# A change to a kernel

A Trainium2 kernel in Tile. Each change is traced through the code before it is run; then its result is given, and at the end why.

## The reference

~~~python
import math
import jax, jax.numpy as jnp
from jax import lax
import numpy as np
D_MODEL = 1024
BATCH = 1
SEQ = 1024
DEPTH = 1
PLE_DIM = 256
MIX_WIDTH = D_MODEL
ATTN_WIDTH = MIX_WIDTH // 2
SGU_WIDTH = MIX_WIDTH - ATTN_WIDTH
HEAD_DIM = 64
N_ATTN_HEADS = ATTN_WIDTH // HEAD_DIM
N_SGU_GROUPS = 4
SGU_GROUP_DIM = SGU_WIDTH // N_SGU_GROUPS
SGU_CHUNK = 128
DILATION_PAIRS = ((128, 1), (512, 4), (2048, 16))
QBLK = 128
D_FF = ((8 * D_MODEL + 3 * 256 - 1) // (3 * 256)) * 256
PROJ_COLS = 3 * ATTN_WIDTH + 2 * SGU_WIDTH
EPS = 1e-6
NEG = -1e30
kernel_name = "hybrid_dilated_attn_gmlp_block"
def rmsnorm(x, g):
    xf = x.astype(jnp.float32)
    y = xf * lax.rsqrt(jnp.mean(xf * xf, axis=-1, keepdims=True) + EPS)
    return (y * g.astype(jnp.float32)).astype(x.dtype)
def layernorm(x, g, b):
    xf = x.astype(jnp.float32)
    mu = jnp.mean(xf, axis=-1, keepdims=True)
    xc = xf - mu
    y = xc * lax.rsqrt(jnp.mean(xc * xc, axis=-1, keepdims=True) + EPS)
    return (y * g.astype(jnp.float32) + b.astype(jnp.float32)).astype(x.dtype)
def dilated_branch(q, k, v, slopes, window, dilation):
    B, H, S, hd = q.shape
    span = dilation * QBLK
    s_pad = -(-S // span) * span
    M = s_pad // dilation
    nb = M // QBLK
    n_steps = window // dilation
    pad = ((0, 0), (0, 0), (0, s_pad - S), (0, 0))
    def to_blocks(t):
        t = jnp.pad(t, pad).reshape(B, H, M, dilation, hd).transpose(0, 1, 3, 2, 4)
        return t.reshape(B, H, dilation, nb, QBLK, hd)
    def with_prev(t):
        prev = jnp.pad(t, ((0, 0), (0, 0), (0, 0), (1, 0), (0, 0), (0, 0)))[:, :, :, :-1]
        return jnp.concatenate([prev, t], axis=-2)
    qb = to_blocks(q)
    kc = with_prev(to_blocks(k))
    vc = with_prev(to_blocks(v))
    s = jnp.einsum('bhrnqc,bhrnkc->bhrnqk', qb, kc)
    qi = jnp.arange(QBLK)[:, None]
    ki = jnp.arange(2 * QBLK)[None, :]
    steps = QBLK + qi - ki
    blk = jnp.arange(nb)[:, None, None]
    valid = (steps >= 0) & (steps <= n_steps) & (blk * QBLK - QBLK + ki >= 0)
    dist = (jnp.clip(steps, 0, None) * dilation).astype(jnp.float32)
    bias = -slopes[:, None, None] * dist[None]
    s = s + bias[None, :, None, None]
    s = jnp.where(valid[None, None, None], s, NEG)
    mx = jnp.max(s, axis=-1, keepdims=True)
    e = jnp.exp(s - mx)
    den = jnp.sum(e, axis=-1)
    o = jnp.einsum('bhrnqk,bhrnkc->bhrnqc', e, vc) / den[..., None]
    lse = mx[..., 0] + jnp.log(den)
    o = o.reshape(B, H, dilation, M, hd).transpose(0, 1, 3, 2, 4).reshape(B, H, s_pad, hd)[:, :, :S]
    lse = lse.reshape(B, H, dilation, M).transpose(0, 1, 3, 2).reshape(B, H, s_pad)[:, :, :S]
    return o, lse
def dilated_attention(q, k, v):
    B, S, _ = q.shape
    dtype = q.dtype
    def heads(t):
        return t.reshape(B, S, N_ATTN_HEADS, HEAD_DIM).transpose(0, 2, 1, 3).astype(jnp.float32)
    qh = heads(q) * (HEAD_DIM ** -0.5)
    kh, vh = heads(k), heads(v)
    slopes = 2.0 ** (-8.0 * (jnp.arange(N_ATTN_HEADS, dtype=jnp.float32) + 1.0) / N_ATTN_HEADS)
    outs, lses = [], []
    for window, dilation in DILATION_PAIRS:
        o, l = dilated_branch(qh, kh, vh, slopes, window, dilation)
        outs.append(o)
        lses.append(l)
    w = jax.nn.softmax(jnp.stack(lses, axis=0), axis=0)
    out = jnp.sum(w[..., None] * jnp.stack(outs, axis=0), axis=0)
    return out.transpose(0, 2, 1, 3).reshape(B, S, ATTN_WIDTH).astype(dtype)
def spatial_gating(u, z, ln_g, ln_b, w_s, b_s):
    B, S, _ = u.shape
    nc = S // SGU_CHUNK
    u = jax.nn.gelu(u).reshape(B, S, N_SGU_GROUPS, SGU_GROUP_DIM)
    z = jax.nn.gelu(z).reshape(B, S, N_SGU_GROUPS, SGU_GROUP_DIM)
    z = layernorm(z, ln_g, ln_b)
    zc = z.reshape(B, nc, SGU_CHUNK, N_SGU_GROUPS, SGU_GROUP_DIM)
    causal = jnp.tril(jnp.ones((SGU_CHUNK, SGU_CHUNK), dtype=w_s.dtype))
    wm = w_s * causal[None]
    mixed = jnp.einsum('gij,bnjgc->bnigc', wm, zc) + b_s.T[None, None, :, :, None]
    out = u * mixed.reshape(B, S, N_SGU_GROUPS, SGU_GROUP_DIM)
    return out.reshape(B, S, SGU_WIDTH)
def setup_inputs(seed: int = 0) -> dict:
    key = jax.random.key(seed)
    ks = jax.random.split(key, 20)
    f32 = jnp.float32
    def nrm(k, shape, scale):
        return jax.random.normal(k, shape, f32) * scale
    def gain(k, shape):
        return 1.0 + 0.05 * jax.random.normal(k, shape, f32)
    L = DEPTH
    return {
        "x": jax.random.normal(ks[0], (BATCH, SEQ, D_MODEL), f32),
        "p": jax.random.normal(ks[1], (DEPTH, BATCH, SEQ, PLE_DIM), f32),
        "ln_pre_mix": gain(ks[2], (L, D_MODEL)),
        "w_in": nrm(ks[3], (L, D_MODEL, PROJ_COLS), D_MODEL ** -0.5),
        "sgu_ln_g": gain(ks[4], (L, SGU_GROUP_DIM)),
        "sgu_ln_b": nrm(ks[5], (L, SGU_GROUP_DIM), 0.02),
        "w_spatial": nrm(ks[6], (L, N_SGU_GROUPS, SGU_CHUNK, SGU_CHUNK), SGU_CHUNK ** -0.5),
        "b_spatial": gain(ks[7], (L, N_SGU_GROUPS, SGU_CHUNK)),
        "attn_out_norm": gain(ks[8], (L, ATTN_WIDTH)),
        "sgu_out_norm": gain(ks[9], (L, SGU_WIDTH)),
        "w_out": nrm(ks[10], (L, MIX_WIDTH, D_MODEL), MIX_WIDTH ** -0.5),
        "ln_post_mix": gain(ks[11], (L, D_MODEL)),
        "ln_pre_ffn": gain(ks[12], (L, D_MODEL)),
        "w_gate_up": nrm(ks[13], (L, D_MODEL, 2 * D_FF), D_MODEL ** -0.5),
        "w_down": nrm(ks[14], (L, D_FF, D_MODEL), D_FF ** -0.5),
        "ln_post_ffn": gain(ks[15], (L, D_MODEL)),
        "w_pe_gate": nrm(ks[16], (L, D_MODEL, D_MODEL), D_MODEL ** -0.5),
        "b_pe_gate": nrm(ks[17], (L, D_MODEL), 0.02),
        "w_pe_proj": nrm(ks[18], (L, PLE_DIM, D_MODEL), PLE_DIM ** -0.5),
    }
def reference(x, p, ln_pre_mix, w_in, sgu_ln_g, sgu_ln_b, w_spatial, b_spatial,
              attn_out_norm, sgu_out_norm, w_out, ln_post_mix, ln_pre_ffn, w_gate_up,
              w_down, ln_post_ffn, w_pe_gate, b_pe_gate, w_pe_proj):
    h = x
    splits = [ATTN_WIDTH, 2 * ATTN_WIDTH, 3 * ATTN_WIDTH, 3 * ATTN_WIDTH + SGU_WIDTH]
    for i in range(DEPTH):
        a = rmsnorm(h, ln_pre_mix[i])
        proj = a @ w_in[i]
        q, k, v, u, z = jnp.split(proj, splits, axis=-1)
        attn = dilated_attention(q, k, v)
        sgu = spatial_gating(u, z, sgu_ln_g[i], sgu_ln_b[i], w_spatial[i], b_spatial[i])
        groups = jnp.concatenate([rmsnorm(attn, attn_out_norm[i]),
                                  rmsnorm(sgu, sgu_out_norm[i])], axis=-1)
        mixed = groups @ w_out[i]
        h = h + rmsnorm(mixed, ln_post_mix[i])
        f = rmsnorm(h, ln_pre_ffn[i])
        g, up = jnp.split(f @ w_gate_up[i], 2, axis=-1)
        y = (jax.nn.silu(g) * up) @ w_down[i]
        h = h + rmsnorm(y, ln_post_ffn[i])
        gate = jax.nn.sigmoid(h @ w_pe_gate[i] + b_pe_gate[i])
        h = h + gate * (p[i] @ w_pe_proj[i])
    return h
_drawn_inputs = setup_inputs
def setup_inputs(seed=0):
    import zlib
    import numpy as np
    out = dict(_drawn_inputs(seed))
    spreads = {}
    factors = {'sgu_ln_g': 15.116, 'sgu_ln_b': 30.38, 'b_pe_gate': 29.152, 'b_spatial': 4.555}
    for name, (base, spread) in spreads.items():
        noise = np.random.default_rng([zlib.crc32(name.encode()), seed]).standard_normal(out[name].shape)
        drawn = base * np.exp(spread * noise) if base else spread * noise
        out[name] = __import__('jax').numpy.asarray(drawn.astype(out[name].dtype))
    for name, factor in factors.items():
        out[name] = (out[name] * factor).astype(out[name].dtype)
    return out
~~~

## The kernel

This version passes the check below. Parts that the changes do not touch are left out, as marked.

~~~python
import bisect
import heapq
from contextlib import ExitStack
import numpy as np
import concourse.bass as bass
import concourse.tile as tile
from concourse import mybir
from concourse._compat import with_exitstack
F32 = mybir.dt.float32
F32R = mybir.dt.float32r
AF = mybir.ActivationFunctionType
ALU = mybir.AluOpType
PSUM = bass.MemoryType.PSUM
P = 128
S = 1024
D = 1024
NT = S // P
KT = D // P
H = 8
HD = 64
AW = 512
FF = 2816
NN = FF // P
NG = NN // 2
PLE = 256
EPS = 1e-6
NEG = -1e30
DILATIONS = ((128, 1), (512, 4), (2048, 16))
LO, HI = slice(0, 512), slice(512, 1024)
ADD, SUB, MUL = ALU.add, ALU.subtract, ALU.mult
class Buf:
    def __init__(self, kind, shape, dt, name, group):
        self.kind, self.shape, self.dt, self.name, self.group = kind, shape, dt, name, group
        n = int(np.prod(shape[1:]))
        self.unit = n if kind == "P" else max(1, n // 64)
        self.idx = np.arange(n).reshape(shape[1:])
        self.seen, self.real, self.left, self.born, self.last, self.slot = [], None, 0, None, None, None
        self.until, self.ahead = 0.0, 0
class Ref:
    def __init__(self, buf, path, idx, parts, dt):
        self.buf, self.path, self.idx, self.parts, self.dt = buf, path, idx, parts, dt
    def __getitem__(self, key):
        key = key if isinstance(key, tuple) else (key,)
        a, b, _ = key[0].indices(self.parts[1] - self.parts[0])
        parts = (self.parts[0] + a, self.parts[0] + b)
        return Ref(self.buf, self.path + (lambda v: v[key],), self.idx[key[1:]], parts, self.dt)
    def then(self, f, idx=None, dt=None):
        return Ref(self.buf, self.path + (f,), self.idx if idx is None else idx, self.parts, dt or self.dt)
    def f32(self):
        return self.then(lambda v: v.bitcast(F32), dt=F32)
    def split(self, n):
        idx = self.idx.reshape(-1, n)
        return self.then(lambda v: v.rearrange("p (k n) -> p k n", n=n), idx)
    def flat(self):
        return self.then(lambda v: v.rearrange("p a b -> p (a b)"), self.idx.reshape(-1))
    def over(self, k):
        return self.then(lambda v: v.unsqueeze(1).to_broadcast([P, k, v.shape[-1]]))
    def along(self, n):
        return self.then(lambda v: v.unsqueeze(2).to_broadcast([P, v.shape[-1], n]))
    def ap(self):
        v = self.buf.real
        for f in self.path:
            v = f(v)
        return v
    def mask(self):
        m = 0
        for i in np.unique(self.idx // self.buf.unit):
            m |= 1 << int(i)
        q = 0
        for i in range(self.parts[0] // 32, (self.parts[1] + 31) // 32):
            q |= 1 << i
        return m, q
    @property
    def psum(self):
        return self.buf.kind == "P"
    @property
    def n(self):
        return self.idx.size
# ... lines 79 to 81 left out
LATENCY = {"tensor": 0.06, "vector": 0.04, "scalar": 0.04, "gpsimd": 0.09, "sync": 0.12}
TABLES = {AF.Exp: 1, AF.Gelu_apprx_tanh: 2, AF.Silu: 3, AF.Sigmoid: 4}
class Graph:
    CAP = {"M": 47, "S": 14, "T": 28, "P": 8}
    BYTES = {"M": 4096, "S": 2048, "T": 32}
    MARGIN = 0.25
    WINDOW = 400
    LOOK = {"tensor": 80, "vector": 40, "scalar": 40, "gpsimd": 20, "sync": 12}
    def __init__(self):
        self.ops, self.all, self.uid, self.limits, self.rank = [], [], 0, {}, 0
    def buf(self, kind, shape, dt=F32, group=None):
        self.uid += 1
        b = Buf(kind, list(shape), dt, f"{kind.lower()}_{self.uid}", group)
        return Ref(b, (), b.idx, (0, shape[0]), dt)
    def call(self, engine, what, *args, after=(), **kw):
        o = Op()
        o.i, o.what, o.args, o.kw = len(self.ops), what, args, kw
        o.engines = (engine,) if isinstance(engine, str) else engine
        refs = [v for v in args if isinstance(v, Ref)]
        outs = [kw[k] for k in ("out", "accum_out") if isinstance(kw.get(k), Ref)]
        if "out" not in kw and refs and isinstance(args[0], Ref):
            outs.insert(0, refs.pop(0))
        ins = refs + [v for k, v in kw.items() if isinstance(v, Ref) and k not in ("out", "accum_out")]
        return self.add(o, outs, ins, after)
    def add(self, o, outs, ins, after):
        deps = {id(x): x for x in after}
        o.new = []
# ... lines 109 to 135 left out
    def price(self, o, outs, ins):
        o.cost, o.port, o.table, o.bytes, o.sure = {}, {}, None, 0, 0.0
        n = max([v.n for v in outs[:1] + ins[:1]])
        for e in o.engines:
# ... lines 140 to 178 left out
            o.cost[e], o.port[e] = (busy, done), port
    def order(self):
        ops = self.ops
        n = len(ops)
        for o in ops:
            o.waits = len(o.deps)
            for d in o.deps:
                d.users.append(o)
# ... lines 187 to 195 left out
        group = {}
        engines = ("tensor", "vector", "scalar", "gpsimd", "sync")
        at = dict.fromkeys(engines, 0.0)
# ... lines 199 to 248 left out
        for o in ops:
            o.start = None
            if not o.waits:
                release(o)
        left = n
        while left:
# ... lines 255 to 264 left out
            for e in engines:
                if at[e] > now + 1e-9 or not waiting[e]:
                    continue
                o = pick(e, now)
# ... lines 269 to 307 left out
                for u in o.users:
                    u.waits -= 1
                    if not u.waits:
                        release(u)
                heapq.heappush(events, at[e])
                heapq.heappush(events, now + 0.02)
        return sorted(ops, key=lambda o: (o.start, o.i))
    def issue(self, tc, ctx):
        nc = tc.nc
        pools = {}
        for k in self.CAP:
            space = {"space": PSUM} if k == "P" else {}
            pools[k] = ctx.enter_context(tc.tile_pool(name=f"pool_{k.lower()}", bufs=1, **space))
        fixed = ctx.enter_context(tc.tile_pool(name="fixed", bufs=1))
        for b in self.all:
            if b.kind == "C":
                b.real = fixed.tile(b.shape, b.dt, name=b.name)
            elif b.kind == "D":
                b.real = tc.dram_tile(b.shape, b.dt, name=b.name)
        for o in self.order():
            for b in o.new:
                b.real = pools[b.kind].tile(b.shape, b.dt, tag=f"{b.kind.lower()}{b.slot}", name=b.name)
            real = lambda v: v.ap() if isinstance(v, Ref) else v
            getattr(getattr(nc, o.engine), o.what)(
                *[real(v) for v in o.args], **{k: real(v) for k, v in o.kw.items()}
            )
@with_exitstack
def hybrid_block(ctx: ExitStack, tc, a, out):
    G = Graph()
    def M(dt=F32, shape=(P, 1024), group=None):
        return G.buf("M", shape, dt, group)
    def SM(dt=F32, shape=(P, 512), group=None):
        return G.buf("S", shape, dt, group)
    def PB(shape=(P, 512), group=None):
        return G.buf("P", shape, F32, group)
    def T1(n=1):
        return G.buf("T", (P, 8))[:, :n]
    def C(shape):
        return G.buf("C", shape)
    def DR(shape):
        return G.buf("D", shape)
    def pe(what, *args, **kw):
        return G.call("tensor", what, *args, **kw)
    def dve(what, **kw):
        return G.call("vector", what, **kw)
    def load(dst, src, rate=1.0):
        o = G.call("sync", "dma_start", dst, src)
        o.bytes /= rate
        return o
    def tt(dst, x, y, op=ADD, engines="vector"):
        return G.call(engines, "tensor_tensor", out=dst, in0=x, in1=y, op=op)
    def copy(dst, src):
        return G.call("scalar", "copy", dst, src)
    def act(dst, src, f, **kw):
        return G.call("scalar", "activation", dst, src, f, **kw)
    def split(hi, lo, x, engines="vector"):
        copy(hi, x)
        tt(lo, x, hi.f32(), SUB, engines)
    EITHER = ("vector", "gpsimd")
    AFTER = {}
    w_in, w_out, w_gu, w_dn = (a[n][0] for n in ("w_in", "w_out", "w_gate_up", "w_down"))
    w_pg, w_pp = a["w_pe_gate"][0], a["w_pe_proj"][0]
    def rows(w, k0, nk, c0, ncol):
        return w[k0 * P : (k0 + nk) * P, c0 : c0 + ncol].rearrange("(k p) n -> p k n", p=P)
    def piece_a(w, c0, kk):
        return (512, [rows(w, 4 * kk + 2 * i, 2, c0, 512) for i in range(2)])
    def piece_2(w, c0, c1):
        return (256, [[rows(w, 4 * i, 4, c, P) for c in (c0, c1)] for i in range(2)])
    def piece_r(w, k0):
        return (1024, [rows(w, k0 + i, 1, 0, 1024) for i in range(2)])
    def load_raw(piece, group="raw"):
        n, parts = piece
        raws = []
# ... lines 381 to 389 left out
        return raws
    def split_raw(raws, n, engines="vector", gains=None):
        got = []
        for raw in raws:
# ... lines 394 to 404 left out
    def weights(piece, gains=None):
        return split_raw(load_raw(piece), piece[0], "vector", gains)
    ident, mhalf = C([P, P]), C([P, 8])
    G.call("vector", "memset", mhalf, -0.5)
    def bcast(dst, src):
        load(dst, src.partition_broadcast(P), 0.55)
    def rstd_from(ssq, n, count):
        r, r2 = T1(n), T1(n)
        G.call("gpsimd", "tensor_scalar", out=r, in0=ssq, scalar1=1.0 / count, scalar2=EPS, op0=MUL, op1=ADD)
        tt(r2, r, mhalf[:, :n], ALU.pow, "gpsimd")
        return r2
    def sumsq(x, junk):
        acc = T1()
        act(junk, x, AF.Square, accum_out=acc)
        return acc
    def norm_apply(dst, x, rstd, g):
        dve("scalar_tensor_tensor", out=dst, in0=x, scalar=rstd, in1=g, op0=MUL, op1=MUL)
    def transposed(src, n, group=None):
        ps = PB((P, n, P), group)
        for j in range(n):
            pe("transpose", ps[:, j, :], src[:, j * P : (j + 1) * P], ident)
        return ps
    def mm3(ps, l, r, first, last, **kw):
        pe("matmul", ps, l[0], r[0], start=first, stop=False, **kw)
        pe("matmul", ps, l[0], r[1], start=False, stop=False, **kw)
        pe("matmul", ps, l[1], r[0], start=False, stop=last, **kw)
    def gemm(ps, terms):
        for i, (l, r) in enumerate(terms):
            mm3(ps, l, r, i == 0, i == len(terms) - 1)
        return ps
    def run(gen):
        for _ in gen:
            pass
    class Feat:
        def __init__(self):
            self.t, self.half = {}, {}
        def put(self, key, t, src):
            if key not in self.t:
                self.t[key] = [tuple(M(F32R, (P, 2, 512)) for _ in range(2)) for _ in range(2)]
            c = slice((t % 4) * P, (t % 4 + 1) * P)
            for i in range(2):
                copy(self.t[key][i][0][:, :, c], src[:, 2 * i : 2 * i + 2, :])
            for i in range(2):
                hi, lo = self.t[key][i]
                tt(lo[:, :, c], src[:, 2 * i : 2 * i + 2, :], hi[:, :, c].f32(), SUB)
        def tok(self, key, t, k):
            c = slice((t % 4) * P, (t % 4 + 1) * P)
            return tuple(x[:, k % 2, c] for x in self.t[key][k // 2])
        def wide(self, key, k):
            return tuple(x[:, k % 2, :] for x in self.t[key][k // 2])
        def first(self, t, halves):
            if t % 2 == 0:
                self.half[t] = [M(F32, (P, 2, 512)) for _ in range(2)]
            for j, v in enumerate(halves):
                ps = transposed(v, 4)
                copy(self.half[t // 2 * 2][j][:, t % 2], ps.flat())
                self.put(1 + j, t, ps)
# ... lines 462 to 474 left out
    def winograd_b(q, b, tmp):
        if q == 6:
            tt(b(0, 1), b(1, 1), b(0, 1), SUB)
            tt(b(0, 0), b(0, 1), b(0, 0))
        if q == 5:
            tt(tmp, b(1, 1), b(0, 0), SUB)
            tt(b(1, 0), b(1, 0), b(0, 0), SUB)
        return tmp if q == 5 else b(*{1: (0, 0), 2: (1, 0), 3: (1, 1), 4: (1, 0), 6: (0, 0), 7: (0, 1)}[q])
    ORDER = (1, 2, 6, 5, 7, 3, 4)
# ... lines 484 to 489 left out
    def x_load(t):
        xts[t] = M()
        load(xts[t], x[t * P : (t + 1) * P, :])
# ... lines 493 to 502 left out
        ps = PB()
        pe("matmul", ps, ones, g_raw[:, cs], start=True, stop=True)
        G.call("vector", "tensor_copy", g_pre[:, cs], ps)
    A = Feat()
    def x_chain(t):
        xt, xn = xts.pop(t), [SM(), SM()]
        rstd = rstd_from(sumsq(xt, M()), 1, D)
        for v, cs in zip(xn, (LO, HI)):
            norm_apply(v, xt[:, cs], rstd, g_pre[:, cs])
        (A.first if t < 4 else A.second)(t, xn)
    def v_out(t, terms):
        v = SM()
        copy(v, gemm(PB(), [(A.tok(q, t, k), w[k]) for q, w in terms for k in range(4)]))
        load(vd[t * P : (t + 1) * P], v)
# ... lines 517 to 547 left out
        ps = PB((P, 4, P))
# ... lines 549 to 555 left out
    def z_norm(z):
        mv = T1(8).split(2)
        for g in range(4):
            st = T1(6)
            dve("bn_stats", out=st, in_=z[:, g, :])
            dve("bn_aggr", out=mv[:, g, :], in_=st)
        rs = rstd_from(mv[:, :, 1], 4, 1.0)
        for g in range(4):
            dve("tensor_scalar", out=z[:, g, :], in0=z[:, g, :], scalar1=mv[:, g, 0:1], scalar2=rs[:, g : g + 1],
                op0=SUB, op1=MUL)
        tt(z, z, lng.over(4), MUL)
        tt(z, z, lnb.over(4), ADD)
    def mix(t, z, u):
        ps = PB((P, 4, P))
        for g in range(4):
            pe("matmul", ps[:, g, :], wmT[:, g, :], z[:, g, :], start=True, stop=True)
        for g in range(4):
            ug = u[:, g * P : (g + 1) * P]
            dve("scalar_tensor_tensor", out=ug, in0=ps[:, g, :], scalar=bsp[:, g : g + 1], in1=ug, op0=ADD, op1=MUL)
        load(sgud[t * P : (t + 1) * P], u)
    def in_products(c0, c1, mm):
        raws = {}
        for q in ORDER:
# ... lines 579 to 587 left out
            for k in range(4):
                tmp = SM() if q == 5 else None
                w = winograd_b(q, lambda j, c: raws[j, c][k // 2][:, k % 2 * 512 : k % 2 * 512 + 512], tmp)
                hl = M(F32R, (P, 2, 512), "whl")
                split(hl[:, 0], hl[:, 1], w)
                for i in range(4):
                    mm(q, banks[i], i, k, q in (1, 2, 5) and k == 0, k == 3, hl)
            yield q, banks
    zs, us = {}, {}
    def zu_mm(q, ps, i, k, first, last, hl):
        mm3(ps, A.tok(q, i, k), (hl[:, 0], hl[:, 1]), first, last, skip_group_check=True)
    def gelu(v, src):
        AFTER["gelu"] = act(v, src, AF.Gelu_apprx_tanh)
    for q, banks in in_products(2048, 1536, zu_mm):
        for i in range(4):
            if q in (1, 6, 5):
                v, t = {1: (zs, i), 6: (us, i), 5: (us, i + 4)}[q]
                v[t] = SM()
                copy(v[t], banks[i])
            elif q == 4:
                zs[i + 4] = SM()
                gelu(zs[i + 4], banks[i])
            else:
                v = {2: zs, 3: us}.get(q, us)[i + 4 * (q == 7)]
                tt(v, banks[i], v)
                gelu(v, v)
            if q in (2, 4):
                z_norm(zs[i + 4 * (q == 4)].split(P))
            if q in (3, 4):
                t = i + 4 * (q == 4)
                mix(t, zs.pop(t).split(P), us.pop(t))
    qf, kf = [M() for _ in range(4)], [M() for _ in range(4)]
    def qk_mm(q, ps, i, k, first, last, hl):
        cs = slice(i * P, (i + 1) * P)
        mm3(ps, (hl[:, 0, cs], hl[:, 1, cs]), A.wide(q, k), first, last, skip_group_check=True)
    for q, banks in in_products(0, AW, qk_mm):
        for i in range(4):
            dst = {1: qf[i][:, LO], 2: qf[i][:, LO], 6: kf[i][:, LO], 3: kf[i][:, LO],
                   5: kf[i][:, HI], 7: kf[i][:, HI], 4: qf[i][:, HI]}[q]
            if q in (1, 6, 5, 4):
                copy(dst, banks[i])
            else:
                tt(dst, banks[i], dst)
    qk = {}
    def prepare(pr):
        (qh, ql), (kh, kl) = hl = [(M(F32R), M(F32R)) for _ in range(2)]
        for cs in (LO, HI):
            G.call("scalar", "mul", qh[:, cs], qf[pr][:, cs], HD**-0.5)
            dve("scalar_tensor_tensor", out=ql[:, cs], in0=qf[pr][:, cs], scalar=HD**-0.5, in1=qh[:, cs].f32(),
                op0=MUL, op1=SUB)
            split(kh[:, cs], kl[:, cs], kf[pr][:, cs])
        top, bot = slice(0, HD), slice(HD, P)
        q1, k1, l1 = M(F32R), M(F32R), M(F32R)
        for dst, src in ((k1, kh), (l1, kl)):
            load(dst[bot].f32(), src[bot].f32(), 0.75)
            load(dst[top].f32(), src[bot].f32(), 0.75)
        load(q1[bot].f32(), qh[bot].f32(), 0.75)
        load(q1[top].f32(), ql[bot].f32(), 0.75)
        load(kh[bot].f32(), kh[top].f32(), 0.75)
        load(kl[bot].f32(), kl[top].f32(), 0.75)
        load(qh[bot].f32(), ql[top].f32(), 0.75)
        qk[pr] = ((qh, kh, kl), (q1, k1, l1))
    den, rden = C([P, H, NT]), C([P, H, NT])
    G.call("vector", "memset", den, 0.0)
    att = {}
    def unit(pr, hh, Pq, vhl, bias):
        h = 2 * pr + hh
        q2, k2, l2 = qk[pr][hh]
        es = []
        for i in (2 * Pq, 2 * Pq + 1):
            n = P * (i + 1)
            e = M() if Pq > 1 or not es else es[0][:, 512:]
            qs = slice(i * P, (i + 1) * P)
            prev = None
            for c0 in range(0, n, 512):
                c1 = min(n, c0 + 512)
                ps = PB(group="score")[:, : c1 - c0]
                pe("matmul", ps, q2[:, qs], k2[:, c0:c1], start=True, stop=False)
                pe("matmul", ps, q2[:, qs], l2[:, c0:c1], start=False, stop=True)
                m = T1()
                o = (7 - i) * P
                dve("tensor_tensor_reduce", out=e[:, c0:c1], in0=ps, in1=bias[:, o + c0 : o + c1], scale=-1.0,
                    scalar=3.0e38 if prev is None else prev, op0=ADD, op1=ALU.min, accum_out=m)
                prev = m
            AFTER["exp"] = act(e[:, :n], e[:, :n], AF.Exp, bias=prev, scale=-1.0,
                               accum_out=den[:, h, i : i + 1], after=[AFTER["gelu"]])
            es.append(e)
        nj = 2 * Pq + 2
        po = PB(group="av")[:, :256]
        for b in range(nj // 2):
            ps = PB((P, 2, 256), "turn")
            for jj in range(2):
                j = 2 * b + jj
                for ii in range(1 if j == nj - 1 else 0, 2):
                    c = (ii if j < nj - 1 else 0) * P
                    pe("transpose", ps[:, jj, c : c + P], es[ii][:, j * P : (j + 1) * P], ident)
            w = 512 if b < nj // 2 - 1 else 384
            eh, el = SM(F32R, (P, 2, 256)), SM(F32R, (P, 2, 256))
            split(eh.flat()[:, :w], el.flat()[:, :w], ps.flat()[:, :w])
            for jj in range(2):
                j = 2 * b + jj
                lone = j == nj - 1
                for s, ee in ((0, eh), (1, el)):
                    pe("matmul", po[:, P:] if lone else po, vhl[:, j, :],
                       ee[:, jj, :P] if lone else ee[:, jj, :], start=j == 0 and s == 0, stop=lone and s == 1)
        oT = SM()[:, :256]
        copy(oT, po)
        pt = PB((P, 2, P), "turn")
        for ii in range(2):
            pe("transpose", pt[:, ii, :], oT[:, ii * P : (ii + 1) * P], ident)
        t0 = 2 * Pq
        dve("reciprocal", out=rden[:, h, t0 : t0 + 2], in_=den[:, h, t0 : t0 + 2])
        if Pq not in att:
            att[Pq] = M(F32, (P, 2, AW))
        c = pr * P + hh * HD
        dst = att[Pq][:, :, c : c + HD]
        copy(dst, pt[:, :, HD:])
        tt(dst, pt[:, :, :HD], dst)
        tt(dst, dst, rden[:, h, t0 : t0 + 2].along(HD), MUL)
    gain = {}
    def group_chain(v, junk):
        rstd = rstd_from(sumsq(v, junk), 1, AW)
        hl = M(F32R, (P, 2, 4, P))
        split(hl[:, 0], hl[:, 1], transposed(v, 4))
        return rstd, hl
    def half_terms(hl, wp):
        return [((hl[:, 0, k], hl[:, 1, k]), wp[k]) for k in range(4)]
    ws, wa, part = [], [], {}
    def gated(t):
        if t == 0:
            ws.extend(weights(piece_a(w_out, nh * 512, 1), sgu_gain) for nh in range(2))
        v = SM()
        load(v, sgud[t * P : (t + 1) * P])
        part[t] = M()
        rstd, hl = group_chain(v, part[t][:, LO])
        for nh, cs in enumerate((LO, HI)):
            act(part[t][:, cs], gemm(PB(group="fill"), half_terms(hl, ws[nh])), AF.Copy, scale=rstd)
            yield 12
    p, wpp = a["p"][0][0], []
    def ple(t):
        if t == 0:
            wpp.extend(weights(piece_r(w_pp, 0)))
        pt = SM()[:, :PLE]
        load(pt, p[t * P : (t + 1) * P, :])
        ps = PB((P, 2, P), "fill")
        for k in range(2):
            pe("transpose", ps[:, k, :], pt[:, k * P : (k + 1) * P], ident)
        pair = SM(F32R, (P, 2, PLE))
        split(pair[:, 0], pair[:, 1], ps.flat())
        for cs in (LO, HI):
            ps = gemm(PB(group="fill"), [
                (tuple(pair[:, i, k * P : (k + 1) * P] for i in range(2)), tuple(v[:, cs] for v in wpp[k]))
                for k in range(2)
            ])
            pp = SM()
            copy(pp, ps)
            load(ppd[t * P : (t + 1) * P, cs], pp)
            yield 7
    F, kept = Feat(), {}
    def attn_out(t):
        if t == 0:
            wa.extend(weights(piece_a(w_out, nh * 512, 0), attn_gain) for nh in range(2))
            for n, src in (("post", "ln_post_mix"), ("ffn", "ln_pre_ffn")):
                gain[n] = M()
                bcast(gain[n], a[src][0])
        rstd, hl = group_chain(att[t // 2][:, t % 2], SM())
        for nh, cs in enumerate((LO, HI)):
            ps = gemm(PB(), half_terms(hl, wa[nh]))
            dve("scalar_tensor_tensor", out=part[t][:, cs], in0=ps, scalar=rstd, in1=part[t][:, cs], op0=MUL, op1=ADD)
    def h_chain(t):
        xt, f, m = M(), M(), part[t]
        load(xt, x[t * P : (t + 1) * P, :])
        norm_apply(m, m, rstd_from(sumsq(m, f), 1, D), gain["post"])
        tt(m, m, xt, ADD, EITHER)
        load(h1d[t * P : (t + 1) * P], m)
        norm_apply(m, m, rstd_from(sumsq(m, f), 1, D), gain["ffn"])
        kept[t] = m
    raws, early, y_even = {}, {}, []
    def halves_of(t):
        m = kept.pop(t)
        return m[:, LO], m[:, HI]
    def block(n, q):
        tmp = SM(F32, (P, 4, P)) if q == 5 else None
        return winograd_b(q, lambda j, c: raws[n][j].split(2 * P)[:, :, c * P : (c + 1) * P], tmp)
    def product(n, q, s, ps, first):
        hl = M(F32R, (P, 2, 4, P), "whl")
        split(hl[:, 0], hl[:, 1], s)
        for k in range(4):
            mm3(ps, (hl[:, 0, k], hl[:, 1, k]), F.wide(q, k), first and k == 0, k == 3,
                skip_group_check=True)
    def first_products(n):
        both = M(F32, (P, 2, 512))
        p1, gate0 = early[n] = both[:, 0], both[:, 1]
        raw = M(F32, (P, 8, P), "raw")
        load(raw, rows(w_gu, 0, 8, n * P, P))
        ps = PB()
        product(n, 1, raw[:, :4], ps, True)
        copy(p1, ps)
        yield 12
        ps = PB()
        product(n, 2, raw[:, 4:], ps, True)
        tt(gate0, ps, p1)
        yield 12
    def gate_up(n):
        raws[n] = load_raw(piece_2(w_gu, n * P, FF + n * P))
        if n in early:
            (u, gate0), one, p1 = early.pop(n), PB(), None
            p1, u = u, SM()
        else:
            one, two, u, gate0, p1 = PB(), PB(), SM(), SM(), None
            product(n, 1, block(n, 1), one, True)
            copy(u, one)
            product(n, 2, block(n, 2), two, True)
            tt(gate0, two, u)
        act(gate0, gate0, AF.Silu, after=[AFTER["exp"]])
        def read(dst, ps):
            if p1 is None:
                copy(dst, ps)
            else:
                tt(dst, ps, p1)
        product(n, 6, block(n, 6), one, p1 is not None)
        read(u, one)
        three, up1, gate1 = PB(), SM(), SM()
        product(n, 5, block(n, 5), three, True)
        read(up1, three)
        product(n, 7, block(n, 7), one, False)
        tt(up1, one, up1)
        product(n, 3, block(n, 3), three, False)
        tt(u, three, u)
        tt(gate0, gate0, u, MUL)
        product(n, 4, block(n, 4), one, False)
        if p1 is not None:
            tt(gate1, one, p1)
        AFTER["silu"] = act(gate1, one if p1 is None else gate1, AF.Silu)
        tt(gate1, gate1, up1, MUL)
        g = slice((n // 2) * P, (n // 2 + 1) * P)
        if n % 2 == 0:
            y_even[:] = gate0, gate1
            load(sd[1][g], gate0)
        else:
            (e0, e1), (y0, y1) = y_even, (gate0, gate1)
            load(sd[2][g], y0)
            load(sd[4][g], y1)
            s1, s2, s4 = SM(), SM(), SM()
            for q, dst, v, w, op in ((5, s1, e1, y1, ADD), (7, e1, e0, e1, SUB), (6, s2, s1, e0, SUB),
                                     (3, s4, y0, s2, SUB)):
                tt(dst, v, w, op)
                load(sd[q][g], dst)
    def chain(*gens):
        for g in gens:
            yield from g
    def feed(fill, n):
        while n > 0:
            got = next(fill, None)
            if got is None:
                return
            n -= got
    def attention(pr, fills, then=()):
        v = M(F32, (P, 8, P))
        load(v, vd[:, pr * P : (pr + 1) * P].then(lambda x: x.rearrange("(j p) c -> p j c", p=P)))
        biases, vhls = [], []
        for hh in range(2):
            b = M()
            load(b, a["c_bias"][2 * pr + hh])
            biases.append(b)
            vhl = M(F32R, (P, 8, P))
            split(vhl[:, :, 0:HD], vhl[:, :, HD:], v[:, :, hh * HD : (hh + 1) * HD])
            vhls.append(vhl)
        for Pq in range(4):
            for hh in range(2):
                unit(pr, hh, Pq, vhls[hh], biases[hh])
                for fill, share in fills:
                    feed(fill, share * (4 * Pq + 3) / 72.0)
            for t in then[Pq : Pq + 1]:
                t()
    others = chain(*(ple(t) for t in range(NT)), *(gated(t) for t in range(NT)))
    def rows_out(*ts):
        for t in ts:
            attn_out(t)
            h_chain(t)
    prepare(0)
    for pr in range(3):
        attention(pr, [(others, (40, 60, 110)[pr])], [lambda: None, lambda: None, lambda: prepare(pr + 1)])
    attention(3, [(others, 104)], (lambda: None, lambda: rows_out(0, 1), lambda: rows_out(2, 3)))
    run(others)
    ahead = chain(*(first_products(n) for n in range(5)))
    for t in range(4):
        rows_out(t + 4)
        F.first(t, halves_of(t))
    feed(ahead, 24)
    for t in range(4, NT):
        feed(ahead, 24)
        F.second(t, halves_of(t))
    for n in range(NN):
        gate_up(n)
    acc, w_raw = [M() for _ in range(NT)], {}
    USED = {1: ((0, 0),), 2: ((1, 0),), 6: ((0, 1), (1, 1))}
    one = [PB() for _ in range(4)]
    for q in ORDER:
        if q in (2, 5):
            two = [PB() for _ in range(4)]
        banks = two if q in (2, 5, 3) else one
        for g in range(NG):
            for j, c in USED.get(q, ()):
                cs = slice(c * 512, (c + 1) * 512)
                if (g, j) not in w_raw:
                    w_raw[g, j] = M()
                load(w_raw[g, j][:, cs], w_dn[(2 * g + j) * P : (2 * g + j + 1) * P, cs])
            tmp = SM() if q == 5 else None
            s = winograd_b(q, lambda j, c: w_raw[g, j][:, c * 512 : (c + 1) * 512], tmp)
            if g % 2 == 0:
                n = min(2, NG - g)
                r = M(F32, (P, 2, 512), "raw")
                load(r[:, :n], sd[q][g * P : (g + n) * P].then(lambda v: v.rearrange("(g p) c -> p g c", p=P)))
            sv, tv = M(F32R, (P, 2, 512), "whl"), M(F32R, (P, 2, 512), "whl")
            split(sv[:, 0], sv[:, 1], r[:, g % 2])
            split(tv[:, 0], tv[:, 1], s)
            for i in range(4):
                mm3(banks[i], tuple(sv[:, h, i * P : (i + 1) * P] for h in range(2)), (tv[:, 0], tv[:, 1]),
                    g == 0 and q in (1, 2, 5), g == NG - 1, skip_group_check=True)
        for i in range(4):
            low, high = acc[i], acc[4 + i]
            dst = {1: low[:, LO], 2: low[:, LO], 6: low[:, HI], 3: low[:, HI],
                   5: high[:, HI], 7: high[:, HI], 4: high[:, LO]}[q]
            if q in (1, 6, 5, 4):
                copy(dst, banks[i])
            else:
                tt(dst, banks[i], dst)
# ... lines 916 to 919 left out
    def ffn_out(t):
        y, h1, pp = acc[t], M(), M()
        load(h1, h1d[t * P : (t + 1) * P])
        load(pp, ppd[t * P : (t + 1) * P])
        norm_apply(y, y, rstd_from(sumsq(y, M()), 1, D), g_pf)
        tt(y, y, h1)
        hT = M(F32R, (P, 8, P)), M(F32R, (P, 8, P))
        for kk in range(2):
            hi, lo = (v[:, 4 * kk : 4 * kk + 4] for v in hT)
            split(hi, lo, transposed(y[:, kk * 512 : (kk + 1) * 512], 4))
        return y, hT, pp
    def embed(t, nh, n, h2, hT, pp):
        for c in range(0, 512, n):
            cs = slice(nh * 512 + c, nh * 512 + c + n)
            ps, gate = PB()[:, :n], SM()[:, :n]
            gemm(ps, [((hT[0][:, k], hT[1][:, k]), tuple(w[:, c : c + n] for w in wpg[nh][k])) for k in range(KT)])
            tt(gate, ps, b_pe[:, cs])
            act(gate, gate, AF.Sigmoid, after=[AFTER["silu"]])
            tt(gate, pp[:, cs], gate, MUL)
            tt(gate, gate, h2[:, cs])
            load(out[0][t * P : (t + 1) * P, cs], gate)
    h2s = [ffn_out(t) for t in range(4)]
    for nh in range(2):
        for t in range(4):
            embed(t, nh, 512, *h2s[t])
    h2s = [ffn_out(t) for t in range(4, NT)]
    for t in range(4, NT):
        for nh in range(2):
            embed(t, nh, 256 if t == NT - 1 and nh else 512, *h2s[t - 4])
    G.limits = {"raw": 8, "whl": 10, "wsum": 3, "fill": 2, "score": 3, "av": 2, "turn": 2}
    with tc.manual_schedule():
        G.issue(tc, ctx)
def shape_constants():
    row = np.arange(P)[:, None]
    col = np.arange(S)[None, :]
    dist = row + (S - P) - col
    count = sum(
        ((dist >= 0) & (dist % d == 0) & (dist <= w)).astype(np.int64) for w, d in DILATIONS
    )
    logc = np.where(count > 0, np.log(np.maximum(count, 1)), NEG)
    slopes = 2.0 ** -(np.arange(H) + 1.0)
    return {
        "c_causal": np.triu(np.ones((P, P), np.float32)),
        "c_ident": np.eye(P, dtype=np.float32),
        "c_bias": (logc - slopes[:, None, None] * dist).astype(np.float32),
    }
_INS = ['x', 'p', 'ln_pre_mix', 'w_in', 'sgu_ln_g', 'sgu_ln_b', 'w_spatial', 'b_spatial',
        'attn_out_norm', 'sgu_out_norm', 'w_out', 'ln_post_mix', 'ln_pre_ffn', 'w_gate_up',
        'w_down', 'ln_post_ffn', 'w_pe_gate', 'b_pe_gate', 'w_pe_proj']
def kernel(**inputs):
    import concourse.bacc as bacc
    from concourse.bass_utils import run_bass_kernel_spmd
    nc = bacc.Bacc("TRN2", target_bir_lowering=False, num_devices=1, dynamic_dma_scratch_size=1024)
    arrays, aps = {}, {}
    given = {n: np.ascontiguousarray(inputs[n]) for n in _INS}
    given.update(shape_constants())
    for name, v in given.items():
        arrays[f"in_{name}"] = v
        aps[name] = nc.dram_tensor(f"in_{name}", v.shape, mybir.dt.from_np(v.dtype), kind="ExternalInput").ap()
    out = nc.dram_tensor("out_0", (1, S, D), F32, kind="ExternalOutput").ap()
    with tile.TileContext(nc) as tc:
        hybrid_block(tc, aps, out)
    r = run_bass_kernel_spmd(nc, [arrays], core_ids=[0])
    return r.results[0]["out_0"]
~~~

## The check

Each version is built for the chip and then run in the instruction-level simulator with its race detector on. The run must end, and the outputs must be finite and agree with the reference within bounds. A version can fail by a data race, a semaphore race, a deadlock, NaN or inf, wrong values, a read of memory that it has not written, or a refusal by the build. The simulator fills memory that was never written with NaN and refuses most reads of bytes that still belong to an earlier tile. Tile gives a tile its slot at its first write; tiles of one tag take their slots in the order in which the code first writes them, while other ready work may be reordered; a deadlock over slots is found when the kernel is built.

## Change 1, to the kernel above

~~~diff
--- before.py
+++ after.py
@@ -647,63 +647,118 @@
         load(kl[bot].f32(), kl[top].f32(), 0.75)
         load(qh[bot].f32(), ql[top].f32(), 0.75)
         qk[pr] = ((qh, kh, kl), (q1, k1, l1))
-    den, rden = C([P, H, NT]), C([P, H, NT])
-    G.call("vector", "memset", den, 0.0)
-    att = {}
+    den, rden = C([P, H, 4]), C([P, H, 4])
+    att, far, stats = {}, {}, {}
+    std = [DR([4 * S]) for _ in range(4)]
+    def softmax(ps, e, bias, nmax, dsum):
+        dve("tensor_tensor_reduce", out=e, in0=ps, in1=bias, scale=-1.0, scalar=3.0e38, op0=ADD, op1=ALU.min,
+            accum_out=nmax)
+        AFTER["exp"] = act(e, e, AF.Exp, bias=nmax, scale=-1.0, accum_out=dsum, after=[AFTER["gelu"]])
+    def passes(ps, q, k, l):
+        pe("matmul", ps, q, k, start=True, stop=False)
+        pe("matmul", ps, q, l, start=False, stop=True)
     def unit(pr, hh, Pq, vhl, bias):
         h = 2 * pr + hh
         q2, k2, l2 = qk[pr][hh]
-        es = []
-        for i in (2 * Pq, 2 * Pq + 1):
-            n = P * (i + 1)
-            e = M() if Pq > 1 or not es else es[0][:, 512:]
-            qs = slice(i * P, (i + 1) * P)
-            prev = None
-            for c0 in range(0, n, 512):
-                c1 = min(n, c0 + 512)
-                ps = PB(group="score")[:, : c1 - c0]
-                pe("matmul", ps, q2[:, qs], k2[:, c0:c1], start=True, stop=False)
-                pe("matmul", ps, q2[:, qs], l2[:, c0:c1], start=False, stop=True)
-                m = T1()
-                o = (7 - i) * P
-                dve("tensor_tensor_reduce", out=e[:, c0:c1], in0=ps, in1=bias[:, o + c0 : o + c1], scale=-1.0,
-                    scalar=3.0e38 if prev is None else prev, op0=ADD, op1=ALU.min, accum_out=m)
-                prev = m
-            AFTER["exp"] = act(e[:, :n], e[:, :n], AF.Exp, bias=prev, scale=-1.0,
-                               accum_out=den[:, h, i : i + 1], after=[AFTER["gelu"]])
-            es.append(e)
-        nj = 2 * Pq + 2
+        e, at, blocks = M(), 0, {}
+        for ii, i in enumerate((2 * Pq, 2 * Pq + 1)):
+            j0 = 0 if Pq < 2 else 3 if i == 4 else 4
+            n = (i + 1 - j0) * P
+            qs, ks = slice(i * P, (i + 1) * P), slice(j0 * P, (i + 1) * P)
+            ps = PB(group="score")[:, :n]
+            passes(ps, q2[:, qs], k2[:, ks], l2[:, ks])
+            if Pq < 2:
+                nmax, dsum = T1(), den[:, h, i : i + 1]
+            else:
+                c = 4 * hh + i - 4
+                nmax, dsum = (v[:, c : c + 1] for v in stats[pr][:2])
+            softmax(ps, e[:, at : at + n], bias[:, 512:768] if i == 4 else bias[:, 512 - n : 512], nmax, dsum)
+            for j in range(j0, i + 1):
+                blocks.setdefault(j, {})[ii] = e[:, at + (j - j0) * P : at + (j - j0 + 1) * P]
+            at += n
         po = PB(group="av")[:, :256]
-        for b in range(nj // 2):
-            ps = PB((P, 2, 256), "turn")
-            for jj in range(2):
-                j = 2 * b + jj
-                for ii in range(1 if j == nj - 1 else 0, 2):
-                    c = (ii if j < nj - 1 else 0) * P
-                    pe("transpose", ps[:, jj, c : c + P], es[ii][:, j * P : (j + 1) * P], ident)
-            w = 512 if b < nj // 2 - 1 else 384
-            eh, el = SM(F32R, (P, 2, 256)), SM(F32R, (P, 2, 256))
-            split(eh.flat()[:, :w], el.flat()[:, :w], ps.flat()[:, :w])
-            for jj in range(2):
-                j = 2 * b + jj
-                lone = j == nj - 1
+        order = sorted(blocks, key=lambda j: (len(blocks[j]) < 2, j))
+        for b in range(0, len(order), 3 if Pq == 2 else 2):
+            ps = PB((P, 4, P), "turn")
+            places, n = [], 0
+            for j in order[b : b + (3 if Pq == 2 else 2)]:
+                for ii in sorted(blocks[j]):
+                    pe("transpose", ps[:, n + ii - min(blocks[j]), :], blocks[j][ii], ident)
+                places.append((j, min(blocks[j]), n, len(blocks[j])))
+                n += len(blocks[j])
+            eh, el = SM(F32R, (P, 4, P)), SM(F32R, (P, 4, P))
+            split(*(v.flat()[:, : n * P] for v in (eh, el, ps)))
+            for j, i0, at, w in places:
                 for s, ee in ((0, eh), (1, el)):
-                    pe("matmul", po[:, P:] if lone else po, vhl[:, j, :],
-                       ee[:, jj, :P] if lone else ee[:, jj, :], start=j == 0 and s == 0, stop=lone and s == 1)
+                    pe("matmul", po[:, i0 * P : (i0 + w) * P], vhl[:, j, :], ee.flat()[:, at * P : (at + w) * P],
+                       start=j == order[0] and s == 0, stop=j == order[-1] and s == 1)
         oT = SM()[:, :256]
         copy(oT, po)
-        pt = PB((P, 2, P), "turn")
-        for ii in range(2):
-            pe("transpose", pt[:, ii, :], oT[:, ii * P : (ii + 1) * P], ident)
-        t0 = 2 * Pq
-        dve("reciprocal", out=rden[:, h, t0 : t0 + 2], in_=den[:, h, t0 : t0 + 2])
         if Pq not in att:
             att[Pq] = M(F32, (P, 2, AW))
         c = pr * P + hh * HD
         dst = att[Pq][:, :, c : c + HD]
+        turn_back(oT, dst, 2)
+        if Pq < 2:
+            t0 = 2 * Pq
+            dve("reciprocal", out=rden[:, h, t0 : t0 + 2], in_=den[:, h, t0 : t0 + 2])
+            tt(dst, dst, rden[:, h, t0 : t0 + 2].along(HD), MUL)
+    def turn_back(oT, dst, n):
+        pt = PB((P, n, P), "turn")
+        for ii in range(n):
+            pe("transpose", pt[:, ii, :], oT[:, ii * P : (ii + 1) * P], ident)
         copy(dst, pt[:, :, HD:])
         tt(dst, pt[:, :, :HD], dst)
-        tt(dst, dst, rden[:, h, t0 : t0 + 2].along(HD), MUL)
+    def far_unit(pr, hh, vc, bias):
+        q2, k2, l2 = qk[pr][hh]
+        e, ps = SM(F32, (P, 4, P)), PB((P, 4, P), "score")
+        for c in range(4):
+            passes(ps[:, c, :], q2[:, 512 + c :: 4], k2[:, c:512:4], l2[:, c:512:4])
+        for c in range(4):
+            nmax, dsum = (v[:, 4 * hh + c : 4 * hh + c + 1] for v in stats[pr][2:])
+            softmax(ps[:, c, :], e[:, c, :], bias[:, 768:896], nmax, dsum)
+        ps = PB((P, 4, P), "turn")
+        for c in range(4):
+            pe("transpose", ps[:, c, :], e[:, c, :], ident)
+        eh, el = SM(F32R, (P, 4, P)), SM(F32R, (P, 4, P))
+        split(eh.flat(), el.flat(), ps.flat())
+        po = PB((P, 4, P), "av")
+        for c in range(4):
+            pe("matmul", po[:, c, :], vc[:, c, :], eh[:, c, :], start=True, stop=False)
+            pe("matmul", po[:, c, :], vc[:, c, :], el[:, c, :], start=False, stop=True)
+        oT = SM()
+        copy(oT.then(lambda v: v.rearrange("p (s c) -> p c s", c=4)), po)
+        turn_back(oT, far[pr][:, :, hh * HD : (hh + 1) * HD], 4)
+    def merge(pr):
+        nm1, d1, nmf, df = stats.pop(pr)
+        for x, v in enumerate((nmf, df)):
+            load(std[pr][x * S : (x + 1) * S].then(lambda u: u.rearrange("(h s c) -> s h c", h=2, c=4)),
+                 v.then(lambda u: u.rearrange("p (h c) -> p h c", c=4)))
+        rows16 = SM()[:16, :P]
+        load(rows16, std[pr][: 2 * S].then(lambda u: u.rearrange("(r p) -> r p", p=P)))
+        ps = PB(group="turn")[:, :16]
+        pe("transpose", ps, rows16, ident[:16, :16])
+        nm2, d2, nm, w1, w2 = (T1(8) for _ in range(5))
+        G.call("vector", "tensor_copy", nm2, ps[:, :8])
+        G.call("vector", "tensor_copy", d2, ps[:, 8:])
+        tt(nm, nm1, nm2, ALU.min)
+        for w, v, d in ((w1, nm1, d1), (w2, nm2, d2)):
+            tt(w, nm, v, SUB)
+            AFTER["exp"] = act(w, w, AF.Exp, after=[AFTER["gelu"]])
+            tt(d, d, w, MUL)
+        tt(d1, d1, d2)
+        dve("reciprocal", out=d1, in_=d1)
+        o2 = far.pop(pr)
+        for w in (w1, w2):
+            tt(w, w, d1, MUL)
+        heads = lambda v: v.then(lambda u: u.rearrange("p t (h d) -> p t h d", d=HD))
+        for k in range(2):
+            wide = lambda w: w.then(lambda u: u.rearrange("p (h t) -> p t h", t=4)[:, 2 * k : 2 * k + 2, :]
+                                    .unsqueeze(3).to_broadcast([P, 2, 2, HD]))
+            o1, of = heads(att[2 + k][:, :, pr * P : (pr + 1) * P]), heads(o2[:, 2 * k : 2 * k + 2, :])
+            tt(o1, o1, wide(w1), MUL)
+            tt(of, of, wide(w2), MUL)
+            tt(o1, o1, of)
     gain = {}
     def group_chain(v, junk):
         rstd = rstd_from(sumsq(v, junk), 1, AW)
@@ -842,24 +897,35 @@
             if got is None:
                 return
             n -= got
-    def attention(pr, fills, then=()):
+    def attention(pr, fills, then):
         v = M(F32, (P, 8, P))
         load(v, vd[:, pr * P : (pr + 1) * P].then(lambda x: x.rearrange("(j p) c -> p j c", p=P)))
         biases, vhls = [], []
         for hh in range(2):
-            b = M()
+            b = M()[:, :896]
             load(b, a["c_bias"][2 * pr + hh])
             biases.append(b)
             vhl = M(F32R, (P, 8, P))
             split(vhl[:, :, 0:HD], vhl[:, :, HD:], v[:, :, hh * HD : (hh + 1) * HD])
             vhls.append(vhl)
-        for Pq in range(4):
+        vcs = []
+        for vhl in vhls:
+            vcd, vc = DR([512, P]), SM(F32R, (P, 4, P))
+            load(vcd.then(lambda u: u.rearrange("(j p) d -> p j d", p=P)), vhl[:, :4, :].f32())
+            load(vc.f32(), vcd.then(lambda u: u.rearrange("(s c) d -> s c d", c=4)))
+            vcs.append(vc)
+        stats[pr], far[pr] = [T1(8) for _ in range(4)], SM(F32, (P, 4, P))
+        for step in (0, 1, "far", 2, 3):
             for hh in range(2):
-                unit(pr, hh, Pq, vhls[hh], biases[hh])
+                if step == "far":
+                    far_unit(pr, hh, vcs[hh], biases[hh])
+                else:
+                    unit(pr, hh, step, vhls[hh], biases[hh])
                 for fill, share in fills:
-                    feed(fill, share * (4 * Pq + 3) / 72.0)
-            for t in then[Pq : Pq + 1]:
-                t()
+                    feed(fill, share * {0: 3, 1: 7, "far": 5, 2: 4, 3: 7}[step] / 52.0)
+            if step in then:
+                then[step]()
+        merge(pr)
     others = chain(*(ple(t) for t in range(NT)), *(gated(t) for t in range(NT)))
     def rows_out(*ts):
         for t in ts:
@@ -867,8 +933,8 @@
             h_chain(t)
     prepare(0)
     for pr in range(3):
-        attention(pr, [(others, (40, 60, 110)[pr])], [lambda: None, lambda: None, lambda: prepare(pr + 1)])
-    attention(3, [(others, 104)], (lambda: None, lambda: rows_out(0, 1), lambda: rows_out(2, 3)))
+        attention(pr, [(others, (40, 60, 110)[pr])], {1: lambda: prepare(pr + 1)})
+    attention(3, [(others, 104)], {"far": lambda: rows_out(0, 1), 2: lambda: rows_out(2, 3)})
     run(others)
     ahead = chain(*(first_products(n) for n in range(5)))
     for t in range(4):
@@ -951,17 +1017,20 @@
         G.issue(tc, ctx)
 def shape_constants():
     row = np.arange(P)[:, None]
-    col = np.arange(S)[None, :]
-    dist = row + (S - P) - col
-    count = sum(
-        ((dist >= 0) & (dist % d == 0) & (dist <= w)).astype(np.int64) for w, d in DILATIONS
-    )
-    logc = np.where(count > 0, np.log(np.maximum(count, 1)), NEG)
     slopes = 2.0 ** -(np.arange(H) + 1.0)
+    def bias(dist, keep=True):
+        count = sum(((dist >= 0) & (dist % d == 0) & (dist <= w) & keep).astype(np.int64) for w, d in DILATIONS)
+        logc = np.where(count > 0, np.log(np.maximum(count, 1)), NEG)
+        return logc - slopes[:, None, None] * dist
+    own = row + 3 * P - np.arange(4 * P)[None, :]
+    near = row + P - np.arange(2 * P)[None, :]
+    far = 4 * P + 4 * (row - np.arange(P)[None, :])
     return {
         "c_causal": np.triu(np.ones((P, P), np.float32)),
         "c_ident": np.eye(P, dtype=np.float32),
-        "c_bias": (logc - slopes[:, None, None] * dist).astype(np.float32),
+        "c_bias": np.concatenate(
+            [bias(own), bias(near, (near % 4 != 0) | (np.arange(2 * P) >= P)[None, :]), bias(far)], axis=2
+        ).astype(np.float32),
     }
 _INS = ['x', 'p', 'ln_pre_mix', 'w_in', 'sgu_ln_g', 'sgu_ln_b', 'w_spatial', 'b_spatial',
         'attn_out_norm', 'sgu_out_norm', 'w_out', 'ln_post_mix', 'ln_pre_ffn', 'w_gate_up',
~~~

### Trace

1. The hunks, in order:
 - `den, rden` shrink from `[P, H, NT]` to `[P, H, 4]`, and the memset of `den` goes. `far`, `stats` and four DRAM buffers `std` of shape `[4096]` are added.
 - `softmax` and `passes` are new helpers.
 - `unit`: one `e` of 1024 columns, key ranges from `j0`, block list `blocks`/`order`, "turn" banks of shape (P, 4, P), `po` written by sub-slices.
 - `turn_back` is split out; `far_unit` handles query rows 512.. against keys 0..511 by residue mod 4.
 - `merge` combines near and far through `std`, five T tiles, a PE transpose, and broadcast weights.
 - `attention`: bias tile of 896 columns, `vcd`/`vc` copies of V, steps `(0, 1, "far", 2, 3)`, `then` as a dict, `merge(pr)` at the end.
 - Callers and `shape_constants` follow.

2. `den`. Does dropping the memset expose unwritten bytes? Rows with `Pq < 2` write `den[:, h, i : i + 1]` for i = 0..3, and `reciprocal` reads `t0 : t0 + 2` with t0 = 0 or 2, after both. The activation's `accum_out` overwrites: `sumsq` gives it a fresh `T1()` never cleared. Closed.

3. Bias columns. `own` gives dist = row + 384 - col. With `bias[:, 512 - n : 512]` and n = (i+1)·128, dist = 128i + row - c, right for i = 0..3. For i = 5, n = 256, keys start at 512: dist = row + 128 - c, and 640 + row - 512 - c agrees. For i = 7, n = 512: row + 384 - c agrees. For i = 4 the slice `512:768` has 256 columns, n = (4+1-3)·128 = 256, keys from 384: row + 128 - c agrees. `far` = 512 + 4(row - col) is (512+4a+c) - (4b+c).

4. Is any key counted twice or lost? For i ≥ 5, keys below 512 lie at least 129 away, so only distances divisible by 4 count, all in the far pass. For i = 4, tile 3's distances divisible by 4 are masked from near by `near % 4 != 0` and carried by far, with the dilation-1 count. Every far row has a valid key (col = 127 gives dist ≤ 512), every near row its diagonal. The split is exact.

5. `unit`, by hand.
 - Pq = 0: blocks {0:{0,1}, 1:{1}}, order 0, 1; three places.
 - Pq = 1: order 0, 1, 2, 3 in pairs; 4 then 3 places; `e` uses 384 + 512 = 896 columns.
 - Pq = 2: i = 4 gives j 3, 4; i = 5 gives j 4, 5; order 4, 3, 5. Places 0–1, 2, and `n + ii - min` = 3 + 1 - 1 = 3. `po` starts with j = 4 over all 256 columns, then accumulates j = 3 in 0:128 and j = 5 in 128:256.
 - Pq = 3: order 4, 5, 6, 7, as Pq = 1.
 The one start covers every column later added to, so the PSUM accumulate rule in the Trainium skill (add where the bit is set) gives the right sum.

6. `far_unit`. Four groups share a "score" bank, each with its own start. Does a later start destroy an earlier sum? Each group is two matmuls and finishes before the next starts; the Trainium skill's PSUM page says a start clears bits over the bank, not data. `q2[:, 512 + c :: 4]` and `k2[:, c:512:4]` each have 128 elements. `vc[s, c]` holds V row 4s + c, matching key column s. `oT` is written at column 4s + c, so `turn_back` puts token 512 + 128·ii + p at partition p. Indices agree.

7. `attention` and callers. Does `rows_out(0, 1)` at "far" find `part[0]`? Fills before pair 3 are at least 40 + 60 + 110 = 210; `ple` takes 112 and two `gated` 48, so 160 suffices. After step 2 the total is at least 210 + 76 = 286, against 208 needed for `gated(3)`. att[0] and att[1] are complete by then; `attn_out` reads att[2] and att[3] only after `merge(3)`. Slot pressure depends on `order`, `fits`, `pick` and `release`, which are partly left out, and nothing rests on them here.

8. `merge`, the statistics. `std[pr]` has `idx` of zero dimensions; indexing with `()` yields a scalar, for which `size` and `np.unique` work, and `parts` distinguishes rows. Writing `(h s c) -> s h c` puts the value at h·512 + 4s + c; reading 16 rows of 128 gives row 8x + 4h + t. The transpose of [16, 128] with `ident[:16, :16]` gives [128, 16], and columns 4h + t match `c = 4 * hh + i - 4`. nm = min of negated maxima, w = exp(nm - nm1) = exp(m1 - max). The arithmetic holds.

9. `merge`, the broadcast. `wide = lambda w: w.then(lambda u: u.rearrange("p (h t) -> p t h", t=4)[:, 2 * k : 2 * k + 2, :] ...)`. When is `k` read? `then` only appends the inner lambda to `path`; it runs in `ap()` through `for f in self.path: v = f(v)`, which is called by `real` in `issue`. `G.issue(tc, ctx)` comes at the end of `hybrid_block`, long after `merge` has returned. The inner lambda holds the variable `k` of that `merge` call, not its value, and the loop `for k in range(2)` leaves it at 1.
 - Trip k = 0: `att[2 + k]` and `o2[:, 2 * k : 2 * k + 2, :]` are evaluated at once, so data are tiles 4 and 5. The weights are sliced at issue with k = 1: columns t = 2, 3, tiles 6 and 7.
 - Trip k = 1: data tiles 6, 7 with weights t = 2, 3, right.
 Does some default argument bind it? None is printed. By contrast `__getitem__` closes over a `key` local to each call, so its late evaluation is harmless.

10. Effect. Shapes are equal, [P, 2, 2, HD], so nothing is refused; the dependency index covers the whole of `w`, so its reads are issued after its writes, and Tile adds the waits; the weights are finite. Rows 512..767 get, per head, exp(m - max)/den of the token 256 later. These factors are per token and head, so the near/far mix and the head scales are wrong, and the RMS norm over 512 columns removes only a common factor. The error passes through `w_out` into the output.

11. Remaining: the new vector operands begin at partition 0, PSUM is read only by vector and scalar, and `vc` is filled as raw float32 words like `k1`. No other fault is seen. The late-bound `k` holds on every schedule, so the forecast is finite output with wrong values in rows 512..767; an allocation failure in the unprinted scheduler is only a possibility.

Verdict before the run: it gives wrong values (chance of passing: 4 in 100).

### Result

The version gave wrong values.

~~~text
output 0 (1, 1024, 1024): relative error 1.292e-01 (under 2e-2 is asked for); farthest at (0, 519, 247): 2.349946975708008 for 5.518407344818115
~~~

## Trying a fix

Step 9 already found it: the inner lambda of `wide` reads `k` only at issue, when it is 1. The farthest element, row 519, lies in token tile 4, inside the rows 512..767 that step 10 names. The repair must fix `k` when each trip builds the lambda.

~~~diff
--- before.py
+++ after.py
@@ -754,5 +754,5 @@
         heads = lambda v: v.then(lambda u: u.rearrange("p t (h d) -> p t h d", d=HD))
         for k in range(2):
-            wide = lambda w: w.then(lambda u: u.rearrange("p (h t) -> p t h", t=4)[:, 2 * k : 2 * k + 2, :]
+            wide = lambda w, k=k: w.then(lambda u: u.rearrange("p (h t) -> p t h", t=4)[:, 2 * k : 2 * k + 2, :]
                                     .unsqueeze(3).to_broadcast([P, 2, 2, HD]))
             o1, of = heads(att[2 + k][:, :, pr * P : (pr + 1) * P]), heads(o2[:, 2 * k : 2 * k + 2, :])
~~~

The default argument gives each trip's `wide` its own `k`, and the inner lambda closes over that parameter, so trip 0 slices t = 0, 1 and trip 1 slices t = 2, 3. Shapes, dependencies and tile counts stay the same, so the schedule that already ran should be unchanged. The remaining risk is a second numeric fault in the far pass or in `merge` that the wrong weights hid; the indices recounted in the trace speak against it. Chance of passing: 94 in 100.

The patched version passed the check.

The pass confirms that `k` was read too late and bears out the forecast that no second numeric fault was hidden in the far pass or in `merge`; the patched version was not run on a chip. The default argument cures the fault, adds no ordering and gives up nothing of the change. The other printed lambdas either read no loop variable or are called before the trip that made them ends, such as the `lambda: prepare(pr + 1)` that `attention` calls, so no other printed place needs mending.

## Why change 1 failed

The rule comes from the code: a Python closure reads its variable when it is called, and `then` only stores the function for `ap()` to call at issue. Nothing protected these lines before the change, because the blamed lines are new. The wrong slice is in the emitted instructions, so a chip executing that program would compute the same wrong products (not run).

The trace in hindsight. The forecast before the first run was right, and by the right cause. Step 9 decided it, by asking when `k` is read and following `path` through `ap()` to `issue`; step 10 placed the error in the rows where the comparison found its farthest element. These hold when recounted: 112 + 48 = 160, 210 + 76 = 286 and 112 + 96 = 208 in step 7; 384 + 512 = 896 in step 5; row 8x + 4h + t in step 8.

The patched version differs from the failing one only in `k=k`, so its pass settles, for the simulator, the doubts about `std`'s zero-dimensional index, the bias split, the `po` groups and slot pressure. Step 7 left slot pressure to scheduler lines that are partly unprinted and rested nothing on it.

To carry over. When a kernel records view functions and applies them later at issue, check every stored closure for a variable, most often a loop's, that is assigned anew between its making and its call; in a loop, compare it with the slices in the same trip that are taken at once.
